# A change to a kernel

A Trainium2 kernel in Tile. Each change is traced through the code before it is run; then its result is given, and at the end why.

## The inputs

From the reference program:

~~~python
D_MODEL = 1024
BATCH = 1
SEQ = 2048
DEPTH = 1
HEAD_DIM = 64
CONV_WIDTH = D_MODEL // 2
CONV_GROUPS = CONV_WIDTH // HEAD_DIM
CONV_K = 3
LRU_WIDTH = D_MODEL
LRU_HEADS = LRU_WIDTH // HEAD_DIM
LRU_CONV_K = 4
LRU_C = 8.0
MIX_WIDTH = CONV_WIDTH + LRU_WIDTH
IN_COLS = 3 * CONV_WIDTH + 2 * LRU_WIDTH
D_FF = 4 * D_MODEL
EPS = 1e-6
kernel_name = "hymba_style_shortconv_rglru_block"
_drawn_inputs = setup_inputs
def setup_inputs(seed: int = 0) -> dict:
    key = jax.random.key(seed)
    ks = jax.random.split(key, 20)
    L = DEPTH
    nrm = jax.random.normal
    x = nrm(ks[0], (BATCH, SEQ, D_MODEL), jnp.float32)
    norm_mix_g = 1.0 + 0.02 * nrm(ks[1], (L, D_MODEL), jnp.float32)
    w_in = nrm(ks[2], (L, D_MODEL, IN_COLS), jnp.float32) * D_MODEL ** -0.5
    conv_w = nrm(ks[3], (L, CONV_K, CONV_WIDTH), jnp.float32) * CONV_K ** -0.5
    rnn_conv_w = nrm(ks[4], (L, LRU_CONV_K, LRU_WIDTH), jnp.float32) * LRU_CONV_K ** -0.5
    rnn_conv_b = 0.01 * nrm(ks[5], (L, LRU_WIDTH), jnp.float32)
    w_a = nrm(ks[6], (L, LRU_HEADS, HEAD_DIM, HEAD_DIM), jnp.float32) * HEAD_DIM ** -0.5
    b_a = 0.01 * nrm(ks[7], (L, LRU_WIDTH), jnp.float32)
    w_x = nrm(ks[8], (L, LRU_HEADS, HEAD_DIM, HEAD_DIM), jnp.float32) * HEAD_DIM ** -0.5
    b_x = 0.01 * nrm(ks[9], (L, LRU_WIDTH), jnp.float32)
    a_c = jax.random.uniform(ks[10], (L, LRU_WIDTH), jnp.float32, 0.9, 0.999)
    s = a_c ** (1.0 / LRU_C)
    lru_lambda = jnp.log(s) - jnp.log1p(-s)
    g_norm_conv = 1.0 + 0.02 * nrm(ks[11], (L, CONV_WIDTH), jnp.float32)
    g_norm_rnn = 1.0 + 0.02 * nrm(ks[12], (L, LRU_WIDTH), jnp.float32)
    w_out = nrm(ks[13], (L, MIX_WIDTH, D_MODEL), jnp.float32) * MIX_WIDTH ** -0.5
    norm_mlp_g = 1.0 + 0.02 * nrm(ks[14], (L, D_MODEL), jnp.float32)
    w_mlp_in = nrm(ks[15], (L, D_MODEL, D_FF), jnp.float32) * D_MODEL ** -0.5
    w_mlp_out = nrm(ks[16], (L, D_FF, D_MODEL), jnp.float32) * D_FF ** -0.5
    final_norm_g = 1.0 + 0.02 * nrm(ks[17], (D_MODEL,), jnp.float32)
    return {"x": x, "norm_mix_g": norm_mix_g, "w_in": w_in, "conv_w": conv_w,
            "rnn_conv_w": rnn_conv_w, "rnn_conv_b": rnn_conv_b,
            "w_a": w_a, "b_a": b_a, "w_x": w_x, "b_x": b_x,
            "lru_lambda": lru_lambda, "g_norm_conv": g_norm_conv,
            "g_norm_rnn": g_norm_rnn, "w_out": w_out, "norm_mlp_g": norm_mlp_g,
            "w_mlp_in": w_mlp_in, "w_mlp_out": w_mlp_out,
            "final_norm_g": final_norm_g}
def setup_inputs(seed=0):
    import zlib
    import numpy as np
    out = dict(_drawn_inputs(seed))
    spreads = {}
    factors = {'b_a': 28.086,
     'b_x': 21.869,
     'g_norm_conv': 82.129,
     'g_norm_rnn': 62.939,
     'norm_mlp_g': 13.776,
     'final_norm_g': 23.358}
    for name, (base, spread) in spreads.items():
        noise = np.random.default_rng([zlib.crc32(name.encode()), seed]).standard_normal(out[name].shape)
        drawn = base * np.exp(spread * noise) if base else spread * noise
        out[name] = __import__('jax').numpy.asarray(drawn.astype(out[name].dtype))
    for name, factor in factors.items():
        out[name] = (out[name] * factor).astype(out[name].dtype)
    return out
~~~

## The kernel

This version passes the check below. Parts that the changes do not touch are left out, as marked.

~~~python
# ... lines 1 to 5 stand in the diff
from concourse._compat import with_exitstack
from concourse.masks import make_identity
F32 = mybir.dt.float32
F32R = mybir.dt.float32r
AF = mybir.ActivationFunctionType
ALU = mybir.AluOpType
MUL, ADD, SUB, MAX = ALU.mult, ALU.add, ALU.subtract, ALU.max
P = 128
SEQ = 2048
D = 1024
KD = D // P
TB = 512
NB = SEQ // TB
NT = TB // P
NLRU = 8
NCONV = 4
COL_B, COL_C, COL_V, COL_X, COL_G = 0, 512, 1024, 1536, 2560
DFF = 4096
NS = DFF // 512
EPS = 1e-6
TSLOTS = 27
WSLOTS = 15
WARM = 6
AHEAD = 2
OUT_AHEAD = 2
LEAD1 = 2
SUMS1 = 4
LEAD2 = 2
IN_AHEAD = 3
SOONER = 200
PERIOD = 4
BG_FROM = 14
BG_UNITS = 24
BG_STEPS = 2
ORDER = (1, 2, 6, 5, 7, 3, 4)
# ... lines 41 to 55 left out
def block_kernel(
# ... lines 57 to 59 left out
    w_in,
    w_out,
# ... lines 62 to 69 left out
):
    nc = tc.nc
    V = nc.vector
    x = x[0]
    w_in = w_in[0]
    w_out = w_out[0]
# ... lines 76 to 79 left out
    hp = ctx.enter_context(tc.tile_pool(name="hp", bufs=2))
    tp = ctx.enter_context(tc.tile_pool(name="tp", bufs=TSLOTS))
    wp = ctx.enter_context(tc.tile_pool(name="wp", bufs=WSLOTS))
    xp = ctx.enter_context(tc.tile_pool(name="xp", bufs=3))
    sp = ctx.enter_context(tc.tile_pool(name="sp", bufs=4))
    rp = ctx.enter_context(tc.tile_pool(name="rp", bufs=1))
    dp = ctx.enter_context(
        tc.tile_pool(name="dp", bufs=2, space=bass.MemoryType.DRAM)
    )
    psp = ctx.enter_context(
        tc.tile_pool(name="psp", bufs=4, space=bass.MemoryType.PSUM)
    )
    elsewhere = set()
    def temp(name, shape=(P, 2, TB), dt=F32):
        if name in elsewhere:
            return wp.tile(list(shape), dt, tag="w", name=name)
        return tp.tile(list(shape), dt, tag="t", name=name)
    def wtile(name, shape, dt=F32):
        return wp.tile(list(shape), dt, tag="w", name=name)
    def psum(name, shape=(P, 2, TB)):
        return psp.tile(list(shape), F32, tag="ps", name=name)
    def wide(name, extra):
        return xp.tile([P, 2, TB + extra], F32, tag="x", name=name)
    def small(name):
        return sp.tile([P, NT], F32, tag=name, name=name)
    def src_col(w, col):
        v = w[:, col : col + 256].rearrange("(k p) c -> p k c", p=P)
        return [v[:, 0:4, :], v[:, 4:8, :]], (P, 4, 256)
# ... lines 108 to 116 left out
    PAIRED = 2
    UNITS = ("x0", "g0", "x1", "c0", "g1", "x2", "v0", "g2", "x3", "b0", "g3", "c1", "v1", "b1")
    COLS = dict(x=COL_X, g=COL_G, c=COL_C, v=COL_V, b=COL_B)
    for b in range(PAIRED):
        for nm in UNITS:
            units.append((nm, src_col(w_in, COLS[nm[0]] + 256 * int(nm[1]))))
        for pr in range(4):
            units.append(("oB%d" % pr, src_row(w_out, 512 + 256 * pr)))
        for pr in range(2):
            units.append(("oA%d" % pr, src_row(w_out, 256 * pr)))
# ... lines 127 to 130 left out
    def put_by(u, tiles):
        cache[units[u][0]] = []
        for part in tiles:
            row = []
            for t in part:
                d = dp.tile(list(t.shape), F32, name="d_w")
                nc.sync.dma_start(d, t.bitcast(F32))
                row.append(d)
            cache[units[u][0]].append(row)
    def is_kept(u):
        return units[u][0] in cache
    cursor = [0]
    def load_tiles(srcs, shape, name, new):
        tiles = []
        for s in srcs:
            r = new(name, shape)
            nc.sync.dma_start(r, s)
            tiles.append(r)
        return tiles
    def split_into(hi, lo, src, lo_engine=None):
        nc.scalar.copy(hi, src)
        return (lo_engine or V).tensor_tensor(lo, src, hi.bitcast(F32), SUB).ins
    def load_unit(u):
# ... lines 154 to 160 left out
        for hi_d, lo_d in zip(*cache[units[u][0]]):
            for to, d, nm in ((his, hi_d, "w_hi"), (los, lo_d, "w_lo")):
                t = wtile(nm, shape, F32R)
                made_at["sp"] = nc.sync.dma_start(t.bitcast(F32), d).ins
                to.append(t)
        splits[u] = (his, los)
    def split_unit(u, lo_engine=None):
# ... lines 168 to 174 left out
        for r in raws.pop(u):
            hi = wtile("w_hi", shape, F32R)
            lo = wtile("w_lo", shape, F32R)
            split_into(hi, lo, r, lo_engine)
            his.append(hi)
            los.append(lo)
        splits[u] = (his, los)
    def take(nm, ahead=AHEAD, lo_engine=None):
        u = cursor[0]
        assert units[u][0] == nm, (units[u][0], nm)
        cursor[0] += 1
        for v in range(u + 1, u + ahead + 1):
            load_unit(v)
        if ahead and not (u + ahead + 1 < len(units) and is_kept(u + ahead + 1)):
            load_unit(u + ahead + 1)
        for v in range(u + 1, u + ahead + 1):
            split_unit(v, lo_engine)
        if KEEP(u, NU):
            put_by(u, splits[u])
        return splits.pop(u)
    def passes(s, m):
        return [(s[0], m[0]), (s[0], m[1]), (s[1], m[0])]
    def mm_cols(ps, w, h, j, lo=0, hi=TB, ks=range(KD)):
        for k in ks:
            pl = passes(w, h)
            for i, (ws, hs) in enumerate(pl):
                nc.tensor.matmul(
                    ps[:, j, lo:hi],
                    ws[k // 4][:, k % 4, j * P : (j + 1) * P],
                    hs[:, k, lo:hi],
                    start=k == 0 and i == 0,
                    stop=k == KD - 1 and i == len(pl) - 1,
                )
    made = {}
    def col_unit(nm, h, ahead=AHEAD):
# ... lines 210 to 216 stand in the diff
        for ks in (range(4), range(4, KD)):
            for j in range(2):
                mm_cols(ps, w, h, j, ks=ks)
        return ps
    def mm_rows(ps, y, w, j, t, first, final):
        pl = passes(y, w)
        for i, (ys, ws) in enumerate(pl):
            for half in range(2):
                nc.tensor.matmul(
                    ps[:, half, :],
                    ys[:, j, t * P : (t + 1) * P],
                    ws[j][:, 0, half * 512 : (half + 1) * 512],
                    start=first and i == 0,
                    stop=final and i == len(pl) - 1,
                )
    ident = cp.tile([P, P], F32, name="ident")
    make_identity(nc, ident)
    ones_raw = temp("ones_raw", (P, P))
    nc.gpsimd.memset(ones_raw, 1.0)
    ones_r = cp.tile([P, P], F32R, name="ones_r")
    nc.scalar.copy(ones_r, ones_raw)
    ones = ones_r.bitcast(F32)
    xt = {}
    xtt = {}
    def load_x(b, ths=(0, 1)):
        for th in ths:
            for dh in range(2):
                r = temp("x")
                r0 = b * TB + th * 256
                nc.sync.dma_start(
# ... lines 247 to 252 left out
    def load_xt(b, qs=range(4)):
        for q in qs:
            r = temp("xT")
            nc.sync.dma_start(
                r,
                x_t[q * 256 : q * 256 + 256, b * TB : b * TB + TB].rearrange(
# ... lines 259 to 264 left out
    def gain(src):
        g = temp("gain", (P, D))
        nc.sync.dma_start(g, src[None, :].broadcast_to([P, D]))
# ... lines 268 to 273 left out
    def split_gates(r):
        hi = temp("gate_hi", (P, NLRU, P), F32R)
        lo = temp("gate_lo", (P, NLRU, P), F32R)
        split_into(hi, lo, r)
        gates[:] = hi, lo, 0
    gates_kept = []
    def keep_gates():
        for t in gates[:2]:
            d = dp.tile([P, NLRU, P], F32, name="d_gate")
            nc.sync.dma_start(d, t.bitcast(F32))
            gates_kept.append(d)
# ... lines 285 to 293 left out
    nrows = sum(n for _, n in ROWS)
    prm = cp.tile([P, nrows], F32, name="prm")
    nc.sync.dma_start(prm, rows_t)
    for q in range(4):
        r = temp("xT")
        for i in range(2):
            k0 = 256 * q + 128 * i
            nc.sync.dma_start(r[:, i, :], x_t[k0 : k0 + P, 0:TB])
        xtt[0, q] = r
        if q % 2 == 0:
            raws.setdefault(0, []).append(wtile("raw", units[0][1][1]))
# ... lines 305 to 315 left out
    for nm, n in ROWS:
# ... lines 317 to 361 left out
        hi = temp("diag_hi", (P, n, P), F32R)
# ... lines 363 to 369 left out
        hi = temp("diag_hi", (P, n, P), F32R)
# ... lines 371 to 389 left out
    def new_h():
        return (
            hp.tile([P, KD, TB], F32R, tag="h", name="h_hi"),
            hp.tile([P, KD, TB], F32R, tag="h", name="h_lo"),
# ... lines 394 to 409 left out
    ):
        h = new_h()
        for _ in range(WARM):
            nc.tensor.matmul(start_x[:, 0, :P], ones_raw, ones_raw, start=True, stop=True)
        for _ in range(WARM):
            nc.tensor.matmul(start_x[:, 0, :P], ones_raw, ones_raw, start=True, stop=True)
        his = [wtile("w_hi", units[0][1][1], F32R) for _ in range(2)]
        los = [wtile("w_lo", units[0][1][1], F32R) for _ in range(2)]
# ... lines 418 to 449 left out
        raws.pop(0)
        cursor[0] = 1
# ... lines 452 to 511 left out
        hi = temp("y_hi", dt=F32R)
# ... lines 513 to 528 left out
    def stats(acc, n, nm, ps=None):
# ... lines 530 to 544 left out
    def lru_take(pr, psx, row=None):
# ... lines 546 to 552 left out
        nc.gpsimd.tensor_copy(halo[:, c0 : c0 + 2, :], xr_in[:, :, TB : TB + 3])
        return xr_in
    def lru_conv(pr, xr_in):
        c0 = 2 * pr
        xr = temp("xr")
        for j in range(2):
            c = c0 + j
            V.tensor_scalar(
                xr[:, j, :],
                xr_in[:, j, 0:TB],
# ... lines 563 to 567 left out
            for k in range(1, 4):
                V.scalar_tensor_tensor(
                    xr[:, j, :],
                    xr_in[:, j, k : k + TB],
# ... lines 572 to 577 left out
    def lru_split(xr):
        xr_hl = (temp("xr_hi", dt=F32R), temp("xr_lo", dt=F32R))
        made_at["xr_lo"] = split_into(*xr_hl, xr)
        return xr_hl
    def lru_gelu(pr, h, row=None):
# ... lines 583 to 620 left out
    def lru_scan(pr, st, acc):
# ... lines 622 to 633 left out
        nc.gpsimd.tensor_copy(state[:, c0 : c0 + 2, :], v[:, :, TB - 1 : TB])
# ... lines 635 to 646 left out
    def conv_v(pr, h, gc, row=None):
# ... lines 648 to 652 left out
        nc.gpsimd.tensor_copy(haloc[:, c0 : c0 + 2, :], cv[:, :, TB : TB + 2])
# ... lines 654 to 656 left out
        return u, cv[:, :, 0:TB]
    def conv_taps(c0, cv):
        u = temp("u")
        for j in range(2):
            c = c0 + j
            V.tensor_scalar(u[:, j, :], cv[:, j, 0:TB], par("conv_w", c), None, MUL)
            for k in range(1, 3):
                V.scalar_tensor_tensor(
                    u[:, j, :],
                    cv[:, j, k : k + TB],
# ... lines 667 to 677 left out
    def spill(nm, t):
        d = dp.tile(list(t.shape), F32, name="d_" + nm)
# ... lines 680 to 685 left out
    def split_new(src, new, nm, lo_engine=None):
        shape = list(src.shape)
        hi = new(nm + "_hi", shape, F32R)
        lo = new(nm + "_lo", shape, F32R)
        made_at["split"] = split_into(hi, lo, src, lo_engine)
        return hi, lo
    class Up:
# ... lines 693 to 697 left out
        def load(self, fs=range(2)):
            v = w1[:, 512 * self.s : 512 * self.s + 512].rearrange(
                "(h k p) (f c) -> f h p k c", p=P, h=2, f=2
            )
            for f in fs:
                pair = []
                for h in range(2):
                    r = wtile("w1", (P, 4, 256))
                    nc.sync.dma_start(r, v[f, h])
                    pair.append(r)
                if f == 0:
                    self.a11, self.a12 = pair
                else:
                    self.a21, self.a22 = pair
        def sums(self, i):
            tt = V.tensor_tensor
            if i == 6:
                self.s3 = wtile("s3", (P, 4, 256))
                tt(self.s3, self.a11, self.a21, SUB)
                tt(self.a21, self.a21, self.a22, ADD)
                self.s2 = self.a11
                tt(self.s2, self.a21, self.a11, SUB)
            if i == 3:
                tt(self.a12, self.a12, self.s2, SUB)
        def prepare(self, i):
            src = {1: "a11", 2: "a12", 6: "s2", 5: "a21", 7: "s3", 3: "a12", 4: "a22"}[i]
            self.ready[i] = split_new(getattr(self, src), wtile, "w")
        def multiply(self, i, H):
            w = self.ready.pop(i)
# ... lines 727 to 750 left out
        def drain(self, i, Z):
# ... lines 752 to 763 left out
            tt = V.tensor_tensor
# ... lines 765 to 778 left out
            elif i == 3:
                V.tensor_add(self.c12, self.w, self.c12)
                square(self.c12)
                s3 = temp("z3")
                tt(s3, self.c11, self.c12, SUB)
                keep(7, s3)
                tt(self.c12, self.c12, self.c22, ADD)
                keep(5, self.c12)
                self.z2 = temp("z2")
                tt(self.z2, self.c12, self.c11, SUB)
                keep(6, self.z2)
            elif i == 4:
# ... lines 791 to 795 left out
                tt(z4, c21, self.z2, SUB)
                keep(3, z4)
    class Down:
# ... lines 799 to 804 left out
        def load(self, a, home=None):
            r0 = 1024 * self.s + 512 * a
            v = w2[r0 : r0 + 512, :].rearrange(
                "(f j p) (e n) -> f e p j n", p=P, f=2, e=2
            )
            order = ((11, (0, 0)), (21, (1, 0)), (12, (0, 1)), (22, (1, 1)))
            for n, (nm, (f, e)) in enumerate(order):
                t = temp("w2") if home is None else home[:, n]
                nc.sync.dma_start(t, v[f, e])
                self.b[a, nm] = t
        def fetch(self, i, a, Z):
            self.z[i, a] = refill("z", Z[2 * self.s + a, i])
        def sums(self, a):
            tt = V.tensor_tensor
            b11, b12, b21, b22 = (self.b[a, n] for n in (11, 12, 21, 22))
            t3 = temp("t3")
            tt(t3, b22, b12, SUB)
            tt(b12, b12, b11, SUB)
            t2 = temp("t2")
            tt(t2, b22, b12, SUB)
            self.t.update({(1, a): b11, (2, a): b21, (3, a): b22, (5, a): b12, (6, a): t2, (7, a): t3})
# ... lines 826 to 828 left out
        def prepare(self, i, a):
            z = split_new(self.z.pop((i, a)), wtile, "z")
            self.ready[i, a] = (z, split_new(self.t[i, a] if (i, a) in self.t else self.b[a, {1: 11, 2: 21}[i]], wtile, "w"))
        def multiply(self, i, a):
            z, w = self.ready.pop((i, a))
            if a == 0 and i in (1, 2, 5):
                ps = [psum("dn") for _ in range(2)]
# ... lines 836 to 855 left out
        def multiply_last(self, after):
            pl = []
            for a in range(2):
                z, w = self.ready.pop((4, a))
                pl.append(passes(z, w))
# ... lines 861 to 891 left out
    class Finish:
# ... lines 893 to 913 left out
        def factors(self, t0, n):
            dh = 1 - self.dh
            tt = slice(t0, t0 + n)
# ... lines 917 to 919 left out
            rs = self.rs[:, tt]
            if n == 1:
                V.scalar_tensor_tensor(
                    a, self.ss[dh][:, tt], 1.0 / D, self.ss[self.dh][:, tt], MUL, ADD
                )
            else:
                V.tensor_scalar(a, self.ss[dh][:, tt], 1.0 / D, None, MUL)
                V.tensor_add(a, a, self.ss[self.dh][:, tt])
# ... lines 928 to 936 left out
        def rows(self, t0, n):
            dh = 1 - self.dh
            for t in range(t0, t0 + n):
                rs = self.rs[:, t : t + 1]
                r0 = self.b * TB + t * P
# ... lines 942 to 947 left out
        def tiles(self, other):
# ... lines 949 to 952 left out
            def take_tile(t, ps):
# ... lines 954 to 958 left out
                if held:
                    end(held.pop())
                held.append(t)
                if t == NT - 1:
                    end(held.pop())
            return take_tile
    bcs = [cp.tile([P, TB], F32, name="bcs%d" % i) for i in range(2)]
    factors = {}
    nxt = {}
    def next_part(b, n, ps=None):
# ... lines 969 to 971 left out
        if n < 4:
            th, dh = n // 2, n % 2
            r = temp("xq")
            r0 = b * TB + th * 256
# ... lines 976 to 996 left out
    def next_split(b, q, lo_engine=None):
        ks = slice(2 * q, 2 * q + 2)
        split_into(nxt["h"][0][:, ks], nxt["h"][1][:, ks], xtt[b, q], lo_engine)
    def mixers(b, h, early=None):
        def part(n):
            next_part(b + 1, n)
            if b + 1 == PAIRED:
# ... lines 1004 to 1006 left out
        row = row2 = None
        if b == 0:
            row, row2 = (row0[:, j : j + 1, :].broadcast_to([P, 2, TB]) for j in range(2))
# ... lines 1010 to 1033 left out
        xr = lru_conv(2, x_in)
        ysB[1], accB = lru_scan(1, st, accB)
        xs = lru_split(xr)
        gs = lru_gelu(2, h, row)
        x_in = lru_take(3, col_unit("x3", h), row)
        part(4)
        ysA[0], accA = conv_b(0, h, accA, u)
        st = lru_gates(2, xr, xs, gs)
        xr = lru_conv(3, x_in)
        ysB[2], accB = lru_scan(2, st, accB)
        xs = lru_split(xr)
        gs = lru_gelu(3, h, row)
        gc = conv_c(1, h, row2)
        st = lru_gates(3, xr, xs, gs)
        ysB[3], accB = lru_scan(3, st, accB)
        fold(accB)
        part(6)
        load_x(b)
        yB = split_y(ysB[0], "g_norm_rnn", 0)
        u = conv_v(1, h, gc, row)
        y1 = split_y(ysB[1], "g_norm_rnn", 2)
        ysA[1], accA = conv_b(1, h, accA, u)
        return ysA, [yB, y1] + ysB[2:], accA, accB
    def conv_stats(acc):
        fold(acc)
        return stats(acc, 512, "A")
    HALVES = {
        "x0": ("x0", "x1"), "x1": ("x2", "x3"), "g0": ("g0", "g1"), "g1": ("g2", "g3"),
        "c": ("c0", "c1"), "v": ("v0", "v1"), "b": ("b0", "b1"),
    }
# ... lines 1064 to 1159 stand in the diff
    class In(Up):
        def load(self, i):
            if (self.s, i) in sums_of:
                ds = sums_of[self.s, i]
            else:
                f, k = {1: (0, 0), 2: (0, 1), 4: (1, 1)}[i]
                ds = [part[k] for part in cache[HALVES[self.s][f]]]
            row = []
            for d, nm in zip(ds, ("w_hi", "w_lo")):
                t = wtile(nm, (P, 4, 256), F32R)
                nc.sync.dma_start(t.bitcast(F32), d)
                row.append(t)
            self.ready[i] = tuple(row)
    LAST = (6, 7, 4, 5, 3)
    def mixers2(b, H, rest, st):
        elsewhere.update(("xr", "xr_hi", "xr_lo", "r", "gi", "gc", "bq"))
        ins = {nm: In(nm) for nm in PORDER}
        seq = [(nm, i) for nm in PORDER[:2] for i in ORDER[:2]]
        seq += [(nm, i) for nm in PORDER[:2] for i in ORDER[2:]]
        seq += [(nm, i) for nm in PORDER[2:-2] for i in ORDER]
        seq += [(nm, i) for nm in PORDER[-2:] for i in ORDER[:2]]
        seq += [(nm, i) for i in LAST for nm in PORDER[-2:]]
        x_in, v_of, s_of, gc, us = {}, {}, {}, {}, {}
        accA, accB = [], []
        yA = [[None] * 2 for _ in range(2)]
        yB = [[None] * 4 for _ in range(2)]
        st.update(accA=accA, accB=accB, yA=yA, yB=yB)
        stt, ts, tt = V.scalar_tensor_tensor, V.tensor_scalar, V.tensor_tensor
        todo = {}
        def at(n, fn, *args):
            todo.setdefault(min(n, len(seq) - 1), []).append((fn, *args))
        def square(y, q):
            return nc.scalar.activation(q, y, AF.Square).ins
        def add_rows(acc, n, q):
            if not acc:
                acc.append(temp("acc"))
                acc.append([False] * 2)
# ... lines 1197 to 1203 left out
        def spill_y(y):
            d = dp.tile(list(y.shape), F32, name="d_y")
            nc.scalar.dma_start(d, y)
            return d
        class Chain:
            def __init__(self, pr, n):
                self.key, self.c0 = (pr, n), 2 * pr
            def conv(self, j):
                src = x_in[self.key] if j == 0 else x_in.pop(self.key)
# ... lines 1213 to 1216 left out
                ts(o, src[:, j, 0:TB], par("rnn_conv_w", c), par("rnn_conv_b", c), MUL, ADD)
                for k in range(1, 4):
                    stt(o, src[:, j, k : k + TB], par("rnn_conv_w", 8 * k + c), o, MUL, ADD)
            def split(self):
                self.hl = lru_split(self.xr)
# ... lines 1222 to 1261 left out
            def scan(self):
# ... lines 1263 to 1269 left out
                nc.gpsimd.tensor_copy(state[:, c0 : c0 + 2, :], v[:, :, TB - 1 : TB])
                v_of[self.key] = v
            def times(self):
                s, v = s_of[self.key], v_of[self.key]
                V.tensor_mul(s, v, s)
            def out(self):
                pr, n = self.key
                s, v = s_of.pop(self.key), v_of[self.key]
# ... lines 1278 to 1283 left out
            def add(self):
                add_rows(accB, self.key[1], v_of.pop(self.key))
        chains = [Chain(m // 2, m % 2) for m in range(8)]
        for at_n in range(PERIOD, PERIOD * 11):
            m, phase = divmod(at_n, PERIOD)
            def put(m, name, *args):
                if 0 <= m < len(chains):
                    at(at_n, getattr(chains[m], name), *args)
            if phase == 0:
                put(m - 3, "times")
                put(m - 2, "gates", 0)
                put(m - 3, "out")
            elif phase == 1:
                put(m - 3, "add")
                put(m - 2, "gates", 1)
                put(m - 2, "tanh")
            elif phase == 2:
                put(m - 2, "decay")
            else:
                put(m - 1, "split")
                put(m - 2, "scan")
# ... lines 1305 to 1311 left out
        def gelu(key):
            nc.scalar.activation(s_of[key], s_of[key], AF.Gelu_apprx_tanh)
        for n, key in ((4, (0, 0)), (14, (0, 1)), (14, (1, 1)), (27, (2, 0)), (30, (2, 1)), (30, (3, 1))):
            at(n, gelu, key)
        def with_halo(t, hal, c0, n):
            m = hal.shape[2]
            nc.gpsimd.tensor_copy(t[:, :, 0:m], hal[:, c0 : c0 + 2, :])
            nc.gpsimd.tensor_copy(hal[:, c0 : c0 + 2, :], t[:, :, TB : TB + m])
# ... lines 1320 to 1336 left out
        def complete(at_n, kind, k, f, n, t, ps):
# ... lines 1338 to 1341 left out
            if kind == "x":
# ... lines 1343 to 1345 left out
                for key in keys:
                    with_halo(x_in[key], halo, 2 * pr, n)
# ... lines 1348 to 1354 left out
            elif kind == "v":
                g = gc.pop((pr, n))
# ... lines 1357 to 1361 left out
                for key in keys:
                    cv = x_in.pop(key)
                    with_halo(cv, haloc, 2 * pr, n)
                    def taps(key=key, cv=cv):
                        us[key] = conv_taps(2 * pr, cv)
                    todo.setdefault(at_n, []).append((taps,))
            else:
                u = us.pop((pr, n))
# ... lines 1370 to 1376 left out
                todo.setdefault(at_n + 1, []).append((add_rows, accA, n, t))
# ... lines 1378 to 1392 left out
        for n in range(-IN_AHEAD, len(seq)):
            m = n + IN_AHEAD
            if m < len(seq):
                ins[seq[m][0]].load(seq[m][1])
            if n < 0:
                continue
            nm, i = seq[n]
# ... lines 1400 to 1403 left out
            for fn, *args in todo.pop(n, ()):
                fn(*args)
            rest(n)
            for fn, *args in todo.pop(n, ()):
                fn(*args)
        for fn, *args in todo.pop(len(seq)):
            fn(*args)
    def w_out_rows(b, ysB, accB, during):
        po = [psum("po") for _ in range(NT)]
        held = []
        for pr in range(4):
# ... lines 1415 to 1420 left out
            for t in range(NT):
                if pr < 2 and t == 3:
                    held.append((y, w))
# ... lines 1424 to 1426 left out
            if pr == 0 and b + 1 == PAIRED:
                next_part(b + 2, 8, po[3][:, 1, :])
            if pr == 1:
                if b + 1 <= PAIRED:
                    next_part(b + 1, 8, po[3][:, 0, :])
                rB = stats(accB, D, "B", po[3][:, 1, 0:NT])
# ... lines 1433 to 1442 left out
            ps = psum("tps", (P, KD, P))
        for k in range(KD):
            nc.tensor.transpose(ps[:, k, :], xs[:, k // 4, k % 4 * P : (k % 4 + 1) * P], ident)
        for q in range(4):
            nc.scalar.copy(r[q][:, :, t * P : (t + 1) * P], ps[:, 2 * q : 2 * q + 2, :])
    def w_out_conv(b, ysA, rA, ahead, after, held=1, between=None):
        gmlp = gain(norm_mlp_g[0])
        ws = [take("oA0", ahead=ahead), take("oA1", ahead=0)]
        ys = [
            y if isinstance(y, tuple) else split_y(y, "g_norm_conv", 2 * pr)
            for pr, y in enumerate(ysA)
        ]
        xs = []
        for t in range(NT):
            po = psum("po")
            for pr in range(2):
                for j in range(2):
                    mm_rows(po, ys[pr], ws[pr], j, t, pr == 0 and j == 0, pr == 1 and j == 1)
            if between and t == 1:
                between()
            for dh in range(2):
                xv = x_half(b, t, dh)
                V.scalar_tensor_tensor(xv, po[:, dh], rA[:, t : t + 1], xv, MUL, ADD)
            n_xs, root = norm_tile(b, t, gmlp)
            xs.append(n_xs)
            if t % 2:
                for dh in range(2):
                    keep_x[b, t // 2, dh] = spill("x2", xt[b, t // 2, dh])
            if t and t - 1 < NT - held:
# ... lines 1472 to 1478 stand in the diff
    hs = {}
    def operand(i, tiles):
        H[i] = tuple((lambda k, n=n: tiles[n][k // 2][:, k % 2, :]) for n in range(2))
        return tiles
    def new_operand(i):
        return operand(i, [[temp("H%d" % i, dt=F32R) for _ in range(2)] for _ in range(2)])
    def split_pair(i, srcs):
        t = new_operand(i)
        for q in range(2):
            split_into(t[0][q], t[1][q], srcs[q])
    def first_operands():
        r = []
        for i in (1, 2):
            w = hp.tile([P, 2, 4, TB], F32R, tag="h", name="H%d" % i)
            operand(i, [[w[:, n, 2 * q : 2 * q + 2] for q in range(2)] for n in range(2)])
            r.append(w)
        return r
    def split_first(ws, n, src):
        i, q = n // 2, n % 2
        ks = slice(2 * q, 2 * q + 2)
        split_into(ws[i][:, 0, ks], ws[i][:, 1, ks], src)
    def other_sums(r0, r1, t2, q):
        V.tensor_tensor(r0[q], r1[q], r0[q], SUB)
        V.tensor_tensor(t2[q], r1[2 + q], r0[q], SUB)
    def later_operands(n, r0, r1, t2):
        if n == 4:
            for q in range(2):
                V.tensor_tensor(r1[q], r1[2 + q], r1[q], SUB)
            split_pair(7, r1[:2])
# ... lines 1508 to 1535 left out
    class WOut:
# ... lines 1537 to 1539 left out
        def load(self, i, g):
            row = []
            for n in range(2):
                t = wtile("w_o", (P, 2, TB), F32R)
                if i > 3:
                    nc.sync.dma_start(t.bitcast(F32), out_sums[i, g][n])
                else:
                    parts = cache[OUT_ROWS[i > 1][g]][n]
                    c = 512 * (i == 3)
                    for j in range(2):
                        nc.sync.dma_start(t[:, j].bitcast(F32), parts[j][:, 0, c : c + 512])
                row.append(t)
            self.w[i, g] = row
        def split(self, i, g, src):
            hi, lo = temp("y_hi", dt=F32R), temp("y_lo", dt=F32R)
            split_into(hi, lo, src)
            self.y[i, g] = hi, lo
# ... lines 1557 to 1575 left out
    def load_x_half(b, dh):
        for th in range(2):
            r = temp("x")
            r0 = b * TB + th * 256
# ... lines 1580 to 1588 left out
    def pair_before_mlp(b, ups):
# ... lines 1590 to 1593 left out
        tt = V.tensor_tensor
        todo = [(i, g) for g in (0, 1) for i in (1, 2)] + [(i, 2) for i in (1, 2)]
        todo += [(i, g) for i in (6, 5, 3, 7, 4) for g in range(3)]
        def load(n):
            for i, g in todo[:n]:
                o.load(i, g)
            del todo[:n]
        def rest(n):
# ... lines 1602 to 1607 left out
            if n == 39:
                for k in range(2):
                    raws_y = hp.tile([P, 4, 2, TB], F32, tag="h", name="y_raw")
# ... lines 1611 to 1614 left out
            if n == 41:
                fetch(1, (3,))
                for g in B:
                    o.split(1, g, y[0, 0, g])
            if n == 42:
# ... lines 1620 to 1622 left out
                st["rB"], st["aB"] = rstd_rows(ps, D, "B")
                sums(0, wtile)
            if n == 43:
                for g in B:
                    o.split(2, g, y[0, 1, g])
                load(1)
            if n == 44:
                load(1)
            if n == 46:
                Y[1] = psum("wo_y")
                quotient(0)
                load(1)
            if n == 47:
                load(1)
# ... lines 1637 to 1639 left out
        B = (0, 1)
# ... lines 1641 to 1645 left out
        def quotient(k):
            ps = Y[1 - k][:, 0, :NT]
            stats_of(st["accA"][0], k, ps)
            q, _ = rstd_rows(ps, 512, "A%d" % k)
# ... lines 1650 to 1653 left out
        def first_sum(g, new):
            s1[g] = new("s1", (P, 2, TB))
            tt(s1[g], y[1, 0, g], y[1, 1, g], ADD)
        def third_sum(g):
            tt(y[1, 0, g], y[0, 0, g], y[1, 0, g], SUB)
# ... lines 1659 to 1661 left out
        def second_sum(g):
            tt(y[0, 0, g], s1[g], y[0, 0, g], SUB)
        def fourth_sum(g):
            tt(y[0, 1, g], y[0, 1, g], y[0, 0, g], SUB)
# ... lines 1666 to 1677 left out
        X = [psum("wo_x") for _ in range(2)]
        load(2)
        for k in range(2):
# ... lines 1681 to 1687 left out
            tt(lo, y[0, k, 2], hi.bitcast(F32), SUB)
            o.y[1 + k, 2] = hi, lo
        for t in range(NT):
            o.multiply(1, t, X, B, True, False)
# ... lines 1692 to 1699 left out
        row = bcs[1]
        for g in B:
            o.split(6, g, y[0, 0, g])
        nc.scalar.copy(row, Y[1][:, 1, :])
        load(3)
# ... lines 1705 to 1713 left out
        hi, lo = temp("y_hi", dt=F32R), temp("y_lo", dt=F32R)
# ... lines 1715 to 1717 left out
        tt(lo, y[0, 0, 2], hi.bitcast(F32), SUB)
# ... lines 1719 to 1729 left out
        def prepare(i, src, n):
            if n == 0:
                load(3)
            if n < 3:
                o.split(i, n, src[n])
# ... lines 1735 to 1741 left out
        Y = [psum("wo_w") for _ in range(2)]
# ... lines 1743 to 1752 left out
        ups[0].load((0,))
        raw0 = [temp("raw0") for _ in range(4)]
# ... lines 1755 to 1771 left out
    def turns(r0):
        r1 = [temp("r1") for _ in range(4)]
        t2 = [temp("T2") for _ in range(2)]
        h56 = []
        def rest(t, xs):
# ... lines 1777 to 1780 left out
            for q in range(2):
# ... lines 1782 to 1784 left out
                split_into(h56[0][0][q][:, :, sl], h56[0][1][q][:, :, sl], t2[q][:, :, sl])
                split_into(h56[1][0][q][:, :, sl], h56[1][1][q][:, :, sl], t1)
        return r1, t2, rest
    def mlp(b, ups, r0, r1, t2, rest, xs, turns_at, prepared):
        Z = {}
        in_mlp.append(b)
        seq = [(s, i) for s in range(3) for i in ORDER[:2]]
        seq += [(s, i) for s in range(3) for i in ORDER[2:]]
        seq += [(s, i) for s in range(3, NS) for i in ORDER]
        downs = [Down(s) for s in range(NS // 2)]
        for n in range(-LEAD1, len(seq)):
            m = n + LEAD1
            if prepared <= m < len(seq):
                ups[seq[m][0]].prepare(seq[m][1])
            m = n + SUMS1
            if 0 <= m < len(seq):
                ups[seq[m][0]].sums(seq[m][1])
            if n == -LEAD1:
                ups[1].load((0,))
                ups[0].load((1,))
            if n < 0:
                continue
            s, i = seq[n]
            ups[s].multiply(i, H)
            if s == NS - 1 and i in (3, 4):
                downs[0].prepare(1, i - 3)
            ups[s].drain(i, Z)
            if n == 0:
                ups[2].load((0,))
            for t in turns_at.get(n, ()):
                rest(t, xs[t])
# ... lines 1816 to 1824 stand in the diff
                ups[s + 1].load()
            if s == NS - 1:
                if i in (1, 2):
                    if i == 2:
                        downs[0].fetch(1, 0, Z)
                        downs[0].fetch(1, 1, Z)
                    downs[0].load(i - 1, hp.tile([P, 4, 2, 512], F32, tag="h", name="w2_first"))
                if i == 6:
                    downs[0].fetch(2, 0, Z)
                    downs[0].fetch(2, 1, Z)
                if i == 5:
                    downs[0].sums(0)
                if i == 7:
                    downs[0].sums(1)
                    downs[0].fetch(6, 0, Z)
                if i == 3:
                    for th in range(2):
                        xt[b, th, 0] = refill("x2", keep_x[b, th, 0])
        more = b + 2 < NB
        seq = [(s, i, a) for s in range(NS // 2) for i in ORDER for a in range(2)]
        fetched = 5
        for n in range(-LEAD2, len(seq)):
            m = n + LEAD2
            if m < len(seq):
                s, i, a = seq[m]
                if m > 1:
                    downs[s].prepare(i, a)
                if s and a == 0 and i in (1, 2):
                    downs[s].sums(i - 1)
                if a == 0 and i in (6, 5):
                    downs[s].last_sum(i == 5)
            for at, bb, dh in ((1, b, 1), (3, b + 1, 1), (9, b + 1, 0)):
                if n == at:
                    for th in range(2):
                        xt[bb, th, dh] = refill("x2", keep_x[bb, th, dh])
            if n < 0:
                continue
            while fetched < min(n + LEAD2 + 3, len(seq)):
                s, i, a = seq[fetched]
                downs[s].fetch(i, a, Z)
                fetched += 1
            s, i, a = seq[n]
            end = s == NS // 2 - 1
            if not (end and i == 4):
                downs[s].multiply(i, a)
                if a == 1:
                    downs[s].drain(i, b)
            elif a == 1:
# ... lines 1873 to 1879 stand in the diff
                    load_xt(b + 2)
                    hw = first_operands()
                if i in (7, 3):
                    q = 2 * (i == 3) + a
                    next_scale(b + 2, q)
                    split_first(hw, q, xtt[b + 2, q])
                if (i, a) == (3, 0):
                    load_xt(b + 3)
                if i == 4:
                    for q in (2 * a, 2 * a + 1):
                        next_scale(b + 3, q)
            if end and (i, a) == (5, 0):
                ends = [Finish(b, 0), Finish(b + 1, 1)]
                ends[0].first()
            if end and (i, a) == (3, 1):
                for t in range(NT):
                    ends[0].add(t, None)
            if end and (i, a) == (7, 1):
                ends[1].first()
        if more:
            xr0, xr1 = ([xtt[b + 2 + n, q] for q in range(4)] for n in range(2))
            xt2 = [temp("T2") for _ in range(2)]
            for q in range(2):
                other_sums(xr0, xr1, xt2, q)
            split_pair(6, xt2)
            hs["r"] = xr0, xr1, xt2
    for b in range(0, NB, 2):
        ups = [Up(s, b < PAIRED) for s in range(NS)]
        if b < PAIRED:
            ysA, ysB, accA, accB = mixers(b, h)
            load_xt(b + 1)
            def during(pr):
                next_scale(b + 1, pr)
                if pr == 0:
                    next_h()
                next_split(b + 1, pr)
            w_out_rows(b, ysB, accB, during)
            raw0 = [temp("raw0") for _ in range(4)]
            xs = w_out_conv(b, ysA, conv_stats(accA), 2, lambda t, xs: turn(xs, t, raw0))
            h = nxt["h"]
            h0 = []
            keep_gates()
            def early():
                turn(xs[-1], NT - 1, raw0)
                h0.extend(spill("h0", r) for r in raw0)
            ysA, ysB, accA, accB = mixers(b + 1, h, early)
            r0 = []
            hw = []
            def during(pr):
                if pr == 0:
                    r0.extend(refill("h0", d) for d in h0)
                    hw.extend(first_operands())
# ... lines 1932 to 1937 stand in the diff
            with tc.manual_schedule(engines={nc.tensor.engine}):
                xs = w_out_conv(b + 1, ysA, rA, 1, rest, 2)
                mlp(b, ups, r0, r1, t2, rest, xs, {0: (2,), 1: (3,)}, 0)
        else:
            with tc.manual_schedule(
                engines={nc.tensor.engine, nc.scalar.engine, nc.vector.engine}
            ):
                xs, r0 = pair_before_mlp(b, ups)
            r1, t2, rest = turns(r0)
            with tc.manual_schedule(engines={nc.tensor.engine}):
                mlp(b, ups, r0, r1, t2, rest, xs, {0: (0, 2), 1: (1,), 2: (3,)}, 2)
_INS = ["x", "w_in", "w_out", "norm_mlp_g", "w_mlp_in", "w_mlp_out", "final_norm_g",
        "x_t", "rows_t", "gate_w"]
_OUTS = [((1, 2048, 1024), "float32")]
def kernel(**inputs):
    import numpy as _np
    import concourse.bacc as _bacc
    import concourse.tile as _tile
    from concourse import mybir as _mybir
    from concourse.bass_utils import run_bass_kernel_spmd as _run
    nc = _bacc.Bacc("TRN2", target_bir_lowering=False, num_devices=1, dynamic_dma_scratch_size=2048)
    arrays, args = {}, []
    def rows(name):
        if name == "b_x_swapped":
            return inputs["b_x"].reshape(-1, 2, P // 2)[:, ::-1].reshape(-1, P)
        return inputs[name].reshape(-1, P)
    def gate_w():
        both = [_np.asarray(inputs[n]).reshape(NLRU, 2, P // 2, P // 2) for n in ("w_a", "w_x")]
        heads = [
            _np.concatenate([both[(g + e) % 2][:, e] for g in range(2)], axis=-1)
# ... lines 1968 to 1970 left out
    made = {
        "x_t": lambda: inputs["x"][0].T,
        "rows_t": lambda: _np.concatenate([rows(n) for n, _ in ROWS]).T,
        "gate_w": gate_w,
    }
    for name in _INS:
# ... lines 1977 to 1979 left out
        args.append(nc.dram_tensor(f"in_{name}_dram", a.shape, _mybir.dt.from_np(a.dtype), kind="ExternalInput").ap())
    for i, (shape, dtype) in enumerate(_OUTS):
        dt = _mybir.dt.from_np(_np.dtype(dtype))
        args.append(nc.dram_tensor(f"out_{i}_dram", shape, dt, kind="ExternalOutput").ap())
# ... lines 1984 to 1987 left out
~~~

## The check

Each version is built for the chip and then run in the instruction-level simulator with its race detector on. The run must end, and the outputs must be finite and agree with the reference within bounds. A version can fail by a data race, a semaphore race, a deadlock, NaN or inf, wrong values, a read of memory that it has not written, or a refusal by the build. The simulator fills memory that was never written with NaN and refuses most reads of bytes that still belong to an earlier tile. Tile gives a tile its slot at its first write; tiles of one tag take their slots in the order in which the code first writes them, while other ready work may be reordered; a deadlock over slots is found when the kernel is built.

## Change 1, to the kernel above

~~~diff
--- before.py
+++ after.py
@@ -1,5 +1,4 @@
 from contextlib import ExitStack
-from itertools import chain
 import concourse.bass as bass
 import concourse.tile as tile
 from concourse import mybir
@@ -210,7 +209,7 @@
         if nm in made:
             return made.pop(nm)
         w = take(nm, ahead)
-        if BG_UNITS <= cursor[0] < BG_UNITS + 9:
+        if BG_UNITS <= cursor[0] < BG_UNITS + 7:
             for _ in range(BG_STEPS):
                 step()
         ps = psum("ps_" + nm[0])
@@ -1064,96 +1063,94 @@
     PORDER = ("x0", "g0", "x1", "g1", "c", "v", "b")
     sums_of = {}
     in_mlp = []
+    OUT_ROWS = (("oB0", "oB1", "oA0"), ("oB2", "oB3", "oA1"))
+    out_sums = {}
+    last = []
+    def put(into, key, hi, src, W):
+        row = []
+        for t in (hi.bitcast(F32), src):
+            d = dp.tile(W, F32, name="d_sum")
+            nc.sync.dma_start(d, t)
+            row.append(d)
+        into[key] = row
+    def put_last():
+        if last:
+            put(*last.pop())
     def prepare_sums():
         tt = V.tensor_tensor
-        W = [P, 4, 256]
-        def load(nm, f, k):
-            t = xp.tile(W, F32, tag="x", name="w_in") if in_mlp else temp("w_in", W)
-            unit = HALVES[nm][f]
-            nc.sync.dma_start(t, src_col(w_in, COLS[unit[0]] + 256 * int(unit[1]))[0][k])
-            return t
-        def split(src):
+        def tile_of(nm, W):
+            return xp.tile(W, F32, tag="x", name=nm) if in_mlp else temp(nm, W)
+        def col_loader(nm):
+            W = [P, 4, 256]
+            def load(f, k):
+                t = tile_of("w_in", W)
+                unit = HALVES[nm][f]
+                nc.sync.dma_start(t, src_col(w_in, COLS[unit[0]] + 256 * int(unit[1]))[0][k])
+                return t
+            return load, W
+        def row_loader(g):
+            W = [P, 2, TB]
+            def load(kh, dh):
+                t = tile_of("w_out", W)
+                nm = OUT_ROWS[kh][g]
+                row = 256 * int(nm[2]) + (512 if nm[1] == "B" else 0)
+                v = w_out[row : row + 256, :].rearrange("(j p) n -> p j n", p=P)
+                nc.sync.dma_start(t, v[:, :, 512 * dh : 512 * dh + 512])
+                return t
+            return load, W
+        def split(src, W):
             hi = temp("sum_hi", W, F32R)
             split_into(hi, src.bitcast(F32R), src)
             return hi
-        def put(nm, i, hi, src):
-            row = []
-            for t in (hi.bitcast(F32), src):
-                d = dp.tile(W, F32, name="d_sum")
-                nc.sync.dma_start(d, t)
-                row.append(d)
-            sums_of[nm, i] = row
         for nm in PORDER:
-            a11, a21, a22 = load(nm, 0, 0), load(nm, 1, 0), load(nm, 1, 1)
+            load, W = col_loader(nm)
+            put_last()
+            a21, a11, a22 = load(1, 0), load(0, 0), load(1, 1)
             yield
             yield
             s3 = temp("s3", W)
             tt(s3, a11, a21, SUB)
             tt(a21, a21, a22, ADD)
             yield
-            a12 = load(nm, 0, 1)
+            a12 = load(0, 1)
             tt(a11, a21, a11, SUB)
-            hi = split(s3)
+            hi = split(s3, W)
             yield
-            put(nm, 7, hi, s3)
-            hi = split(a21)
+            put(sums_of, (nm, 7), hi, s3, W)
+            hi = split(a21, W)
             yield
-            put(nm, 5, hi, a21)
+            put(sums_of, (nm, 5), hi, a21, W)
             tt(a12, a12, a11, SUB)
+            hi = split(a11, W)
             yield
-            hi = split(a11)
+            put(sums_of, (nm, 6), hi, a11, W)
+            last.append((sums_of, (nm, 3), split(a12, W), a12, W))
             yield
-            put(nm, 6, hi, a11)
-            hi = split(a12)
-            yield
-            put(nm, 3, hi, a12)
-            yield
-    OUT_ROWS = (("oB0", "oB1", "oA0"), ("oB2", "oB3", "oA1"))
-    out_sums = {}
-    def prepare_out_sums():
-        tt = V.tensor_tensor
-        W = [P, 2, TB]
-        def load(g, kh, dh):
-            t = xp.tile(W, F32, tag="x", name="w_out") if in_mlp else temp("w_out", W)
-            nm = OUT_ROWS[kh][g]
-            row = 256 * int(nm[2]) + (512 if nm[1] == "B" else 0)
-            v = w_out[row : row + 256, :].rearrange("(j p) n -> p j n", p=P)
-            nc.sync.dma_start(t, v[:, :, 512 * dh : 512 * dh + 512])
-            return t
-        def split(src):
-            hi = temp("sum_hi", W, F32R)
-            split_into(hi, src.bitcast(F32R), src)
-            return hi
-        def put(i, g, hi, src):
-            row = []
-            for t in (hi.bitcast(F32), src):
-                d = dp.tile(W, F32, name="d_sum")
-                nc.sync.dma_start(d, t)
-                row.append(d)
-            out_sums[i, g] = row
         for g in range(3):
-            b12, b11, b22 = load(g, 0, 1), load(g, 0, 0), load(g, 1, 1)
+            load, W = row_loader(g)
+            put_last()
+            b12, b11, b22 = load(0, 1), load(0, 0), load(1, 1)
             yield
             yield
             t3 = temp("t3", W)
             tt(t3, b22, b12, SUB)
             tt(b12, b12, b11, SUB)
             yield
-            b21 = load(g, 1, 0)
+            b21 = load(1, 0)
             tt(b22, b22, b12, SUB)
-            hi = split(t3)
+            hi = split(t3, W)
             yield
-            put(7, g, hi, t3)
-            hi = split(b12)
+            put(out_sums, (7, g), hi, t3, W)
+            hi = split(b12, W)
             yield
-            put(5, g, hi, b12)
+            put(out_sums, (5, g), hi, b12, W)
             tt(b21, b21, b22, SUB)
-            hi = split(b22)
+            hi = split(b22, W)
             yield
-            put(6, g, hi, b22)
-            hi = split(b21)
+            put(out_sums, (6, g), hi, b22, W)
+            last.append((out_sums, (4, g), split(b21, W), b21, W))
             yield
-            put(4, g, hi, b21)
+        put_last()
     def step():
         with tc.issue_after(made_at["sp"]):
             steps[0] += next(background, 0) is None
@@ -1472,7 +1469,7 @@
                 with tc.issue_after(root):
                     after(t - 1, xs[t - 1])
         return xs
-    background = chain(prepare_sums(), prepare_out_sums())
+    background = prepare_sums()
     steps = [0]
     keep_x = {}
     H = {}
@@ -1816,9 +1813,8 @@
             if n == 4:
                 ups[1].load((1,))
             later_operands(n, r0, r1, t2)
-            if b < PAIRED and BG_FROM <= n < len(seq) - 9 and i != 3:
-                for _ in range(1 + (n % 3 != 0)):
-                    step()
+            if b < PAIRED and BG_FROM <= n < len(seq) - 7 and i != 3:
+                step()
             if i == 3 and s == 0:
                 ups[2].load((1,))
             if i == 5 and s >= 2 and s + 1 < NS:
@@ -1873,7 +1869,7 @@
                 downs[s].multiply_last(ends[1].tiles(ends[0]))
             if i == 7 and s + 1 < NS // 2:
                 downs[s + 1].load(a)
-            if more and n > 6 and (a == 0 or i == 6) and (s < NS // 2 - 1 or i in (1, 2)):
+            if more and n > 6 and (a == 0 or i in (6, 5, 7, 3)) and (s < NS // 2 - 1 or i in (1, 2)):
                 step()
             if more and s == NS // 2 - 1:
                 if (i, a) == (6, 1):
@@ -1932,6 +1928,7 @@
                 split_first(hw, pr, r0[pr])
                 if pr == 3:
                     ups[0].load((0,))
+            put_last()
             w_out_rows(b + 1, ysB, accB, during)
             rA = conv_stats(accA)
             r1, t2, rest = turns(r0)
~~~

### Trace

1. The diff, in order.
- The import of `chain` goes.
- The `col_unit` window shrinks from 9 to 7 cursor values.
- `OUT_ROWS` and `out_sums` move up above `prepare_sums`, and a shared `put`, `last` and `put_last` now stand at function level. Tiles: DRAM `d_sum`.
- The two generators become one `prepare_sums`, with `tile_of`, `col_loader` and `row_loader`. Tags: `t` (27 slots) and `x` (3 slots). Load order is now a21, a11, a22.
- `split(a11)` moves one yield earlier; the last put of each group is deferred.
- `background = prepare_sums()`.
- Up phase: one step per n, window to `len(seq) - 7`. Down phase: more steps per s.
- An explicit `put_last()` stands before the second `w_out_rows`.

2. Names. The printed use of `chain(` is the `background` line, which is replaced; `Chain` and `chains` are other names. The inner `put` of `mixers2` is local to it. `W` is passed to `split`, `tile_of` and `put`, so no closure reads a later group's W. `OUT_ROWS` is bound in the function body before `row_loader` or `WOut.load` runs. Uses in left-out lines cannot be checked.

3. Does the background finish before its results are read? Yields per column group: two after the loads, then after `tt(a21, ...)`, `split(s3)`, `split(a21)`, `split(a11)` and `last.append`, which makes 7. A row group also has 7. Total 7·7 + 3·7 = 70, and a 71st `next` runs the final `put_last()`.

4. Steps supplied, first part. In `col_unit` the cursor after `take` is 24 to 30 for units c0, g1, x2, v0, g2, x3, b0 of b = 1. That is 7 units × 2 = 14 steps, exactly groups x0 and g0.

5. Steps in the Up phase. `seq` has 56 entries, so n runs 14 to 48, 35 values. i = 3 falls at n = 14, 19, 26, 33, 40, 47, so 29 steps run; running total 43.

6. Steps in the Down phase, `more` true for b = 0. s = 0 gives n = 7, 8, 9, 10, 11, 12 (6). s = 1 and s = 2 give 7 with a = 0 plus 4 with a = 1, 11 each. s = 3 gives 2. That is 30, so 73 are supplied against 71 needed. The final one runs at n = 40, before `mixers2` or `WOut.load` reads `sums_of` or `out_sums`. As a test of the count: the old code yields 63 + 21 = 84, needs 85, and supplies 18 + 46 + 21 = 85. The method agrees.

7. Values for a column group. `tt(s3, a11, a21)`, a21 += a22, a11 = a21 − a11, as before. `split` leaves the low part in its source, so does `split(a11, W)` now destroy a11 before a12 uses it? `tt(a12, a12, a11, SUB)` stands one line earlier, and Tile tracks the write after the read. The hi put under 5 is issued before `hi` is rebound.

8. Keys. 7, 5, 6 and 3 for columns come from s3, a21, a11 and a12; 7, 5, 6 and 4 for rows from t3, b12, b22 and b21. These are the same sources as before, and `In.load` reads `sums_of[self.s, i]`, `WOut.load` reads `out_sums[i, g][n]` with hi first. The deferred tuple carries `split(a12, W)` evaluated before `put` reads a12, so the low part is what gets stored.

9. Is a deferred put ever lost or doubled? Group x0's is popped at g0's first step. g0's stays in `last` after step 14 and the explicit `put_last()` pops it. The first step of x1 at n = 15 finds the list empty. Each later one is popped at the next group's start, the last at step 71. `last` never holds two.

10. Tag `x` in the MLP, 3 slots. a21, a11, a22 fill it. a12's load takes the slot of a22, whose last read is `tt(a21, a21, a22, ADD)`, issued a step earlier. The next group's three loads need a21, a11 and a12 released: puts 5 and 6 are issued in earlier steps and `put_last()` precedes the loads on the same queue. For row groups b21 takes the slot of b11, last read in `tt(b12, b12, b11, SUB)`. No wait points to a later instruction. Each tile is 4096 bytes, no larger than the `wide` tiles.

11. Tag `t` at the end of `mixers` for b = 1. After cursor 30 the pair a12 and its hi stay live through g3, c1, `load_x(b)`, v1 and b1, until the explicit put. Before, nothing was held after cursor 32. Does this overfill 27? Printed live tiles near the end: four x tiles, yB and y1 (4), ysB[2:] (2), ysA (2), one accumulator and a few temporaries, about 15 to 18, plus gates and diagonals that lie partly in left-out lines. Two more seem to fit, but the sum cannot be closed. Releasing the pair before `w_out_rows` keeps it out of the r0 refills.

12. Tag `t` in the Up phase. Positions: n = 15 to 18 are steps 1 to 4, so at n = 19 (i = 3, no step) s3 and its hi are held. The old schedule held none there and at most one at any i = 3. H operands 3 to 7 take 5·4 = 20, the pair makes 22, and five remain for z3, z2 and whichever c tiles use this tag. z3 is followed at once by `keep(7, s3)`, which by its name spills it, and `z2` comes later. Homes of c11, c12 and c22 are in left-out lines. With three of them here, 22 + 3 + 2 = 27 still fits; this is the narrowest place.

13. Tag `t` in the Down phase. s = 1 ends at n = 26 on step 4 of group g = 1, so t3 and its hi are held across `sums(1)` at n = 28. The old schedule held the same pair at n = 13, across the same call for s = 1, though with s = 0's operands in `hp`. By n = 26 all of s = 1 has been prepared, so those tiles need only issued work to be released. At s = 3 the background ends at n = 40, before `load_xt(b + 2)`.

14. Ordering. New puts are ordinary DMAs with tile dependencies; the Trainium skill's DMA page says that two DMAs on one engine are not ordered by queue, so a later read of `d_sum` needs the completion semaphore, which Tile inserts because the read names the same DRAM tile. No PSUM access changes. `split` keeps its F32R bitcast and engines.

15. Weighing. Counts, keys and data order close. What remains is slot pressure in tag `t` at n = 19 and at the end of `mixers`, where a deadlock would show in the build. The riskiest new access is the late read of a12 and its hi; the `put_last()` before `w_out_rows(b + 1, ...)` closes it. The forecast is a pass, with a deadlock as the main alternative.

Verdict before the run: it passes the check (chance of passing: 80 in 100).

### Result

The version passed the check.

## Why change 1 passed

A near version deadlocked:

~~~text
DeadlockException: Deadlock detected!
Tile w2_first_6125 (needed by I-6126, InstDMACopy from kernel.py::812) is waiting for a slot of tag 'h' of pool 'hp' (bufs=2); all of that tag's slots are held by H1_3623, H2_3624.
Tile H4_4396 (needed by I-4400, InstTensorCopy from kernel.py::150) is waiting for a slot of tag 't' of pool 'tp' (bufs=27); all of that tag's slots are held by H3_4356, H3_4357, H3_4358, H3_4359, H5_3939, H5_3940, H5_3941, H5_3942, H6_3935, H6_3936, H6_3937, H6_3938, H7_4313, H7_4314, H7_4315, H7_4316, h0_3619, h0_3621, s3_3226, snap_4117, snap_4240, snap_4305, snap_4392, sum_hi_3232, w_in_3161, w_in_3163, w_in_3229.
[cut]
~~~

From that version to this one (the hunks that bear on the fault; 4 others are left out):

~~~diff
--- before.py
+++ after.py
@@ -210,5 +210,5 @@
             return made.pop(nm)
         w = take(nm, ahead)
-        if BG_UNITS <= cursor[0] < BG_UNITS + 9:
+        if BG_UNITS <= cursor[0] < BG_UNITS + 7:
             for _ in range(BG_STEPS):
                 step()
@@ -1066,7 +1066,17 @@
     OUT_ROWS = (("oB0", "oB1", "oA0"), ("oB2", "oB3", "oA1"))
     out_sums = {}
+    last = []
+    def put(into, key, hi, src, W):
+        row = []
+        for t in (hi.bitcast(F32), src):
+            d = dp.tile(W, F32, name="d_sum")
+            nc.sync.dma_start(d, t)
+            row.append(d)
+        into[key] = row
+    def put_last():
+        if last:
+            put(*last.pop())
     def prepare_sums():
         tt = V.tensor_tensor
-        last = []
         def tile_of(nm, W):
             return xp.tile(W, F32, tag="x", name=nm) if in_mlp else temp(nm, W)
@@ -1927,4 +1929,5 @@
                 if pr == 3:
                     ups[0].load((0,))
+            put_last()
             w_out_rows(b + 1, ysB, accB, during)
             rA = conv_stats(accA)
~~~

The weak place is the 27 slots of tag `t` between the last step in `mixers` and the next one, at n = 15 of the Up phase. Whatever the generator holds in `tp` at that pause stays through the first products.

The near version's window `BG_UNITS + 9` gave 9 × 2 = 18 steps. With 7 yields per group, that stops four steps into group x1, whose loads still came from `temp` because `in_mlp` was empty. After step four a21, a11, a12, s3 and its hi are live. The message lists exactly these five: three `w_in`, `s3_3226`, `sum_hi_3232`. With sixteen tiles of H3, H5, H6 and H7, two `h0` and four `snap`, that makes 27, and `H4_4396` gets no slot. The line that writes H4 is left out, but `ups[s].multiply(i, H)` needs H4 at n = 10 and again at n = 15, and `step()` puts the background DMAs that would free the five, from n = 15 on, behind the last spill (`tc.issue_after(made_at["sp"])`), so they are issued after that write.

Now `BG_UNITS + 7` gives 14 steps, two whole groups. `put_last()` before `w_out_rows` stores g0's deferred a12 and hi, so nothing of the generator holds a slot there. The old kernel was protected by 9 yields per group: 18 steps were also two groups, with every put done. The rule, that no pause may keep slots which later first writes need when the work that frees them is issued behind those writes, comes from the code and the message.

On a chip. No chip run of this version is shown, and a pass in the simulator leaves that open.

The trace in hindsight. The forecast was right. Steps 4 and 9 decided it: 7 × 2 = 14 steps are two whole groups, and the explicit `put_last()` empties `last`. Recounted: 70 yields, 14 + 29 + 30 = 73 steps, the last needed at n = 40. One detail of step 13 is false: n = 40, where the background ends, lies in s = 2, since s = 3 starts at n = 42; its conclusion, before `load_xt(b + 2)`, holds. Step 11 credited the release only with clearing the r0 refills; the place that broke in the near version is H4's write, which no step tested with a paused group. Steps 11 and 12 rested on left-out lines and estimates of live tiles; the pass settles that both fit. Step 12's account of c11, c12 and c22 remains unshown.

To carry over. When yields per unit of a background generator change, recount where each fixed stepping window stops, and list the tiles of the shared tag that stay live until the next window opens.
